# A change to a kernel

A Trainium2 kernel in raw Bass. Each change is traced through the code before it is run; then its result is given, and at the end why.

## The inputs

From the reference program:

~~~python
D_MODEL = 1024
BATCH = 1
SEQ = 512
DEPTH = 2
GRID_W = 64
CTX_LEN = 256
N_MIXERS = 2
N_HEADS = 16
QK_NOPE_DIM = 64
QK_ROPE_DIM = 32
V_HEAD_DIM = 64
Q_LORA_RANK = 512
KV_LORA_RANK = 256
ROPE_THETA = 10000.0
Q_BLOCK = 128
CONV_WIDTH = 31
N_EXPERTS = 64
TOP_K = 6
N_GROUPS = 8
TOPK_GROUPS = 4
EXPERT_DIM = 256
SHARED_DIM = 256
ROUTED_SCALE = 2.5
EXPERT_BLOCK = 128
NORM_EPS = 1e-6
kernel_name = "hybrid_mla_conformer_moe_dit"
_drawn_inputs = setup_inputs
def setup_inputs(seed: int = 0) -> dict:
    key = jax.random.key(seed)
    ks = iter(jax.random.split(key, 40))
    f32 = jnp.float32
    D = D_MODEL
    n_mla = (DEPTH + N_MIXERS - 1) // N_MIXERS
    n_conv = DEPTH // N_MIXERS
    def nrm(shape, scale):
        return jax.random.normal(next(ks), shape, f32) * scale
    def gain(shape):
        return 1.0 + nrm(shape, 0.1)
    return {
        "x": nrm((BATCH, SEQ, D), 1.0),
        "c": nrm((BATCH, D), 1.0),
        "ctx": nrm((BATCH, CTX_LEN, D), 1.0),
        "c_ctx": nrm((D,), 1.0),
        "mod_w": nrm((DEPTH, D, 6 * D), 0.5 * D ** -0.5),
        "mod_b": nrm((DEPTH, 6 * D), 0.02),
        "norm_mix_w": gain((DEPTH, D)),
        "norm_ffn_w": gain((DEPTH, D)),
        "mla_wq_a": nrm((n_mla, D, Q_LORA_RANK), D ** -0.5),
        "mla_q_norm": gain((n_mla, Q_LORA_RANK)),
        "mla_wq_b": nrm((n_mla, Q_LORA_RANK, N_HEADS * (QK_NOPE_DIM + QK_ROPE_DIM)), Q_LORA_RANK ** -0.5),
        "mla_wkv_a": nrm((n_mla, D, KV_LORA_RANK + QK_ROPE_DIM), D ** -0.5),
        "mla_kv_norm": gain((n_mla, KV_LORA_RANK)),
        "mla_wkv_b": nrm((n_mla, KV_LORA_RANK, N_HEADS * (QK_NOPE_DIM + V_HEAD_DIM)), KV_LORA_RANK ** -0.5),
        "mla_wo": nrm((n_mla, N_HEADS * V_HEAD_DIM, D), (N_HEADS * V_HEAD_DIM) ** -0.5),
        "conv_pw1_w": nrm((n_conv, D, 2 * D), D ** -0.5),
        "conv_pw1_b": nrm((n_conv, 2 * D), 0.02),
        "conv_dw_w": nrm((n_conv, CONV_WIDTH, D), CONV_WIDTH ** -0.5),
        "conv_dw_b": nrm((n_conv, D), 0.02),
        "conv_norm_w": gain((n_conv, D)),
        "conv_norm_b": nrm((n_conv, D), 0.02),
        "conv_pw2_w": nrm((n_conv, D, D), D ** -0.5),
        "conv_pw2_b": nrm((n_conv, D), 0.02),
        "router_w": nrm((DEPTH, D, N_EXPERTS), D ** -0.5),
        "router_bias": nrm((DEPTH, N_EXPERTS), 0.01),
        "exp_w1": nrm((DEPTH, N_EXPERTS, D, EXPERT_DIM), D ** -0.5),
        "exp_w3": nrm((DEPTH, N_EXPERTS, D, EXPERT_DIM), D ** -0.5),
        "exp_w2": nrm((DEPTH, N_EXPERTS, EXPERT_DIM, D), EXPERT_DIM ** -0.5),
        "shared_w1": nrm((DEPTH, D, SHARED_DIM), D ** -0.5),
        "shared_w3": nrm((DEPTH, D, SHARED_DIM), D ** -0.5),
        "shared_w2": nrm((DEPTH, SHARED_DIM, D), SHARED_DIM ** -0.5),
        "final_norm_w": gain((D,)),
    }
def setup_inputs(seed=0):
    import zlib
    import numpy as np
    out = dict(_drawn_inputs(seed))
    spreads = {}
    factors = {'conv_pw1_b': 4.622, 'conv_dw_b': 3.816, 'conv_norm_b': 4.478, 'conv_pw2_b': 3.299}
    for name, (base, spread) in spreads.items():
        noise = np.random.default_rng([zlib.crc32(name.encode()), seed]).standard_normal(out[name].shape)
        drawn = base * np.exp(spread * noise) if base else spread * noise
        out[name] = __import__('jax').numpy.asarray(drawn.astype(out[name].dtype))
    for name, factor in factors.items():
        out[name] = (out[name] * factor).astype(out[name].dtype)
    return out
~~~

## The kernel

This version passes the check below. Parts that the changes do not touch are left out, as marked.

~~~python
import concourse.bass as bass
from concourse import mybir
import numpy as np
from contextlib import ExitStack
D = 1024
T = 512
C = 256
H = 16
NOPE, ROPE, VD = 64, 32, 64
QL, KVL = 512, 256
E = 64
K = 6
# ... lines 13 to 15 left out
TAPS = 31
PAD = TAPS // 2
DC = D // 128
TT = T // 128
KEYS = C + T
# ... lines 21 to 25 left out
XMAX = T * K // 128
ROWS = 128 * (E + XMAX)
NONE = 1 << 20
SIDE_TAPS = 9
# ... lines 30 to 44 left out
def build(nc, xT_d, ctxT_d, vec_d, cst_d, mod_w, wq_a, wq_b, wkv_a, wkv_b, wo, pw1, pw2,
# ... lines 46 to 49 left out
    L = 2
# ... lines 51 to 54 left out
    with ctx:
        def sb(name, shape, dt=f32):
            return ctx.enter_context(nc.sbuf_tensor(name, shape, dt))
        def sem(name):
            return ctx.enter_context(nc.semaphore(name))
        PS = ctx.enter_context(nc.psum_tensor("PS", [128, 8 * 512], f32))
        def bank(b, n=1):
            return PS[:, b * 512:(b + n) * 512]
# ... lines 63 to 68 left out
        ring = sb("ring", [128, RING * SLOT])
        work = sb("work", [128, 12800])
# ... lines 71 to 86 left out
        unit_i = sb("unit_i", [1, XMAX + 1], i32)
        cs = sb("cs", [128, DC, 32])
        mod = [sb(f"mod{i}", [128, 6, DC, 2]) for i in range(L)]
# ... lines 90 to 94 left out
        def v(name, a=0, b=None):
            lo, hi = VEC[name]
            return vec[:, lo + a:(lo + b if b is not None else hi)]
        def k(name, a=0, b=None):
            lo, hi = CST[name]
            return cst[:, lo + a:(lo + b if b is not None else hi)]
# ... lines 101 to 107 stand in the diff
        wkva_sb = ring[:, AW + DC * QL:AW + DC * QL + DC * KVW].rearrange("p (c f) -> p c f", c=DC)
        wo_sb = ring[:, AW:AW + DC * D].rearrange("p (c f) -> p c f", c=DC)
        wqb_sb = ring[:, 0:8192].rearrange("p (c h f) -> p c h f", c=QL // 128, h=H)
# ... lines 111 to 117 stand in the diff
            return work[:, o[0] - n:o[0]]
        pT = take(2 * 6 * T).rearrange("p (h j t) -> p h j t", h=2, j=6)
        ckv = take(2 * KEYS).rearrange("p (c t) -> p c t", c=2)
        qa = take(4 * T).rearrange("p (c t) -> p c t", c=4)
        kT = [[take(KEYS) for _ in range(2)] for _ in range(2)]
# ... lines 123 to 176 left out
        cst_in, x_in, pool_cst, dve_cst, cs_rdy = (sem(n) for n in ("cst_in", "x_in", "pool_cst", "dve_cst", "cs_rdy"))
        modw_in = [sem(f"modw_in{n}") for n in range(MODBUF)]
        modrow_ps, modrow_sb, modcol_ps, mod_rdy = sem("modrow_ps"), sem("modrow_sb"), sem("modcol_ps"), sem("mod_rdy")
        sq_rdy, sq_used, rs_rdy, nrm_mul, nrm_out = (sem(n) for n in ("sq_rdy", "sq_used", "rs_rdy", "nrm_mul", "nrm_out"))
        aw_in, bw_in, wo_in = sem("aw_in"), sem("bw_in"), sem("wo_in")
        a_ps, a_ev, a_pe = sem("a_ps"), sem("a_ev"), sem("a_pe")
        lsq_rdy, lsq_used, lrs_rdy, lat_rdy = (sem(n) for n in ("lsq_rdy", "lsq_used", "lrs_rdy", "lat_rdy"))
        pj_ps, kv_ev, q_ev, q_rope = sem("pj_ps"), sem("kv_ev"), sem("q_ev"), sem("q_rope")
        s_ps, max_rdy, nmax_rdy, exp_rdy, p_rdy, pT_ps, pT_act, pT_dve, o_ps, o_ev = (
            sem(n) for n in ("s_ps", "max_rdy", "nmax_rdy", "exp_rdy", "p_rdy", "pT_ps", "pT_act", "pT_dve", "o_ps", "o_ev"))
        wo_ps, wo_ev = sem("wo_ps"), sem("wo_ev")
        std_rdy, lstd_rdy = sem("std_rdy"), sem("lstd_rdy")
        zero_out = sem("zero_out")
        den_rdy, dve_step = sem("den_rdy"), sem("dve_step")
# ... lines 191 to 197 stand in the diff
                             "score_ps", "idx_in", "cnt_ps", "nbx_rdy", "end_ps", "passed_rdy", "unit_ps", "unit_rdy", "sh_in", "xg_clr"))
        hd_out = [sem(f"hd_out{s}") for s in range(2)]
        comb_in = [sem(f"comb_in{s}") for s in range(6)]
        col_rdy, xgT_ps, xgT_ev = sem("col_rdy"), sem("xgT_ps"), sem("xgT_ev")
        xg_in = [sem(f"xg_in{s}") for s in range(2)]
        y_out = [sem(f"y_out{s}") for s in range(2)]
        hrow_ps, hrow_sb, comb_used, acc_ps, res_ev = (sem(n) for n in ("hrow_ps", "hrow_sb", "comb_used", "acc_ps", "res_ev"))
        M = []
        for i in range(L):
            m = {n: sem(f"{n}{i}") for n in (
                "up_ps", "gate_rdy", "act_rdy", "actT_ps", "actT_ev", "dn_ps", "y_ev", "t_w", "t_xg", "t_idx",
                "t_xgT_ps", "t_xgT_ev", "t_up", "t_gate", "t_act", "t_actT_ps", "t_actT_ev", "t_dn", "t_yev", "t_yout", "t_tick")}
            m["w_in"] = [sem(f"w_in{i}_{s}") for s in range(RING)]
            M.append(m)
        def jobs():
# ... lines 213 to 222 left out
                (xs, lambda c: oF[:, c, :], T, lambda c: v("fin", c, c + 1), lambda c: zero[:, 0:1], ACT.Identity),
# ... lines 224 to 229 stand in the diff
        LAT = [(1, C, [0, 1], lambda j: ckv[:, j, 0:C], "kvn"), (2, T, [3, 4], lambda j: ckv[:, j, C:KEYS], "kvn"),
               (0, T, [6, 7, 8, 9], lambda j: qa[:, j, :], "qn")]
        LSQ = [g for _, _, gs, _, _ in LAT for g in gs]
        NPAIR = H // 2
        NS = H * TT
        def pT_copy(eng, op, n, scalar):
            m, q, t = n // 8, (n // TT) % 2, n % TT
            eng.wait_ge(pT_ps, n + 1)
            if m:
                eng.wait_ge(o_ps, m)
            j0, j1 = (0, 4) if scalar else (4, 6)
            dst = pT[:, q, j0:j1, t * 128:(t + 1) * 128]
            src = bank(4, 2)[:, j0 * 128:j1 * 128].rearrange("p (j f) -> p j f", j=j1 - j0)
            if scalar:
                op(dst, src, ACT.Copy).then_inc(pT_act, 1)
            else:
                op(dst, src).then_inc(pT_dve, 1)
        block = ctx.enter_context(nc.Block())
        @block.sync
        def _(sp):
            sp.dma_start(cst[:, :], cst_d).then_inc(cst_in, 16)
# ... lines 251 to 263 stand in the diff
                sp.dma_start(bias_sb[:, :], router_bias[i].partition_broadcast(128)).then_inc(rw_in, 16)
                s = RING - 1
                sp.dma_start(w13(s)[:, 0], sh_w1[i].rearrange("(c p) f -> p c f", p=128)).then_inc(sh_in, 16)
                sp.dma_start(w13(s)[:, 1], sh_w3[i].rearrange("(c p) f -> p c f", p=128)).then_inc(sh_in, 16)
                sp.dma_start(w2(s), sh_w2[i].rearrange("(k p) d -> p k d", p=128)).then_inc(sh_in, 16)
                def expert(e, s, done):
# ... lines 270 to 275 stand in the diff
                expert(ds(RING - 1, 1), RING - 1, m["w_in"][RING - 1])
                with nc.sync.Fori(0, E // RING - 1) as g:
                    for r in range(RING):
                        sp.wait_ge(m["dn_ps"], TT + 1 + r + g * RING)
                        expert(ds(g * RING + (RING + r), 1), r, m["w_in"][r])
                sp.wait_ge(unit_rdy, i + 1)
                total = nc.sync.value_load(unit_i[0:1, XMAX:XMAX + 1], min_val=0, max_val=XMAX)
                with nc.sync.If(total > 0):
                    with nc.sync.Fori(0, total) as j:
                        sp.wait_ge(m["dn_ps"], TT + E - 3)
# ... lines 286 to 304 stand in the diff
            load_moe(1)
            sp.wait_ge(nrm_out, 8 * (J_FIN + 1))
            sp.dma_start(out, oF).then_inc(out_dn, 16)
            sp.wait_ge(out_dn, 16)
        @block.gpsimd
        def _(pool):
            nc.gpsimd.memset(ones_b[:, :], 1.0).then_inc(pool_cst, 1)
            nc.gpsimd.memset(mean_w[:, :], 1.0 / D).then_inc(pool_cst, 1)
            pool.wait_ge(cst_in, 32)
# ... lines 314 to 316 left out
            def moe(i):
# ... lines 318 to 356 left out
                total = nc.gpsimd.value_load(unit_i[0:1, XMAX:XMAX + 1], min_val=0, max_val=XMAX)
# ... lines 358 to 372 left out
                with nc.gpsimd.If(total > 0):
                    pool.wait_ge(m["t_yout"], total * 16)
# ... lines 375 to 383 left out
            for n in range(2):
                pool.dma_start(y_rows[64 * E:ROWS, :].rearrange("(u p) (a d) -> p u a d", p=128, a=2)[:, :, n, :],
                               zrow[:, :].unsqueeze(1).to_broadcast([128, E // 2 + XMAX, 512])).then_inc(zero_out, 16)
            moe(0)
            for c in range(DC):
                for q in range(1, SIDE_TAPS):
                    n = c * SIDE_TAPS + q
                    pool.wait_ge(side_mul, n + 1)
                    if q == 1:
                        if c >= 2:
                            pool.wait_ge(cv_rdy, c - 1)
                        before = tap_prod[(n - 1) % 4]
                    else:
                        pool.wait_ge(side_add, n - c - 1)
                        before = side[c % 2]
                    nc.gpsimd.tensor_tensor(side[c % 2], before, tap_prod[n % 4], ALU.add).then_inc(side_add, 1)
            moe(1)
        @block.scalar
        def _(a):
            A = nc.scalar.activation
# ... lines 404 to 417 stand in the diff
                    if n >= 2:
                        a.wait_ge(sq_used, n - 1)
                    A(sq[:, n % 2, 0:w], src(c), ACT.Square).then_inc(sq_rdy, 1)
                a.wait_ge(sq_used, 8 * (j + 1))
# ... lines 422 to 430 stand in the diff
                A(scoreT, bank(0)[0:E, :], ACT.Sigmoid).then_inc(scoreT_rdy, 1)
                for t in range(TT):
# ... lines 433 to 435 left out
                    A(yb[t % 2].rearrange("p (c q) -> p q c", c=DC),
                      bank(1 if t % 2 == 0 else 4, 2).rearrange("p (q c) -> p q c", c=DC), ACT.Copy).then_inc(hrow_sb, 1)
                    a.wait_ge(hrow_sb, t + 1 + i * TT)
                    a.dma_start(h_rows[i][t * 128:(t + 1) * 128, :], yb[t % 2]).then_inc(hd_out[t % 2], 16)
                def silu(w, b, par, big=True):
# ... lines 441 to 443 left out
                    if big:
                        A(gate[par], bank(6)[:, 0:F], ACT.Silu).then_inc(m["gate_rdy"], 1)
                    else:
                        A(gate[par][64:128], bank(6)[0:64, 0:F], ACT.Silu).then_inc(m["gate_rdy"], 1)
# ... lines 448 to 453 left out
                def store(u, wait_n, par, big):
                    a.wait_ge(m["dn_ps"], u + (TT + 1))
                    if not (isinstance(wait_n, int) and wait_n == 0):
                        a.wait_ge(y_out[par], wait_n + i * 16 * E)
                    if big:
                        A(yb[par], bank(4, 2), ACT.Copy).then_inc(m["y_ev"], 1)
                    else:
                        A(yb[par][:, 0:512], bank(4), ACT.Copy).then_inc(m["y_ev"], 1)
# ... lines 462 to 464 left out
                    for half in range(2):
                        src = yb[par][:, half * 512:(half + 1) * 512] if big else yb[par][64 * half:64 * half + 64, 0:512]
                        a.dma_start(rows[:, ds(u, 1), half * 512:(half + 1) * 512].rearrange("p e d -> p (e d)"), src)\
                         .then_inc(y_out[par], 16)
                for w in range(TT):
                    silu(w, w >= 2, w % 2)
                    if w:
                        a.wait_ge(m["dn_ps"], w)
                        A(acc[:, w - 1, :], bank(4, 2), ACT.Copy).then_inc(m["y_ev"], 1)
# ... lines 474 to 478 left out
                a.wait_ge(m["dn_ps"], TT)
                A(acc[:, TT - 1, :], bank(4, 2), ACT.Copy).then_inc(m["y_ev"], 1)
# ... lines 481 to 491 left out
                a.sem_inc(m["t_yev"], 1)
                a.wait_ge(unit_rdy, i + 1)
                total = nc.scalar.value_load(unit_i[0:1, XMAX:XMAX + 1], min_val=0, max_val=XMAX)
                with nc.scalar.If(total > 0):
                    a.wait_ge(y_out[0], 32 * E // 2 + i * 16 * E)
                    with nc.scalar.Fori(0, total) as j:
                        a.wait_ge(m["t_up"], j + 1)
                        A(gate[0], bank(6)[:, 0:F], ACT.Silu).then_inc(m["t_gate"], 1)
                        a.wait_ge(m["t_dn"], j + 2)
                        A(yb[0], bank(4, 2), ACT.Copy).then_inc(m["t_yev"], 1)
                        a.wait_ge(m["t_yev"], j + 2)
                        a.dma_start(y_rows[128 * E:ROWS, :].rearrange("(u p) d -> p u d", p=128)[:, ds(j, 1), :]
# ... lines 504 to 514 stand in the diff
                if s >= 2:
                    a.wait_ge(lsq_used, s - 1)
                if kind == "kv":
                    A(ckv[:, blk, c0:c0 + w], bank(4 + g % 4)[:, 0:w], ACT.Copy)
# ... lines 519 to 524 stand in the diff
                        if s >= len(gs):
                            a.wait_ge(lat_rdy, s + 1 - len(gs))
                        A(rs[:, 0:lw], bank(b)[:, 0:lw], ACT.Sqrt, bias=eps[:, 0:1], scale=D / (128.0 * len(gs))).then_inc(lstd_rdy, 1)
            def kv_out(m, part):
                n = 6 * m + part
                a.wait_ge(pj_ps, n + 1)
# ... lines 531 to 545 left out
            for n in range(NS):
# ... lines 547 to 550 left out
                A(P[n % 2], bank(2 * (n % 2), 2)[:, 0:KEYS], ACT.Exp, bias=smx[:, n % 4, 1:2], scale=SM_SCALE,
                  accum_out=smx[:, n % 4, 2:3]).then_inc(exp_rdy, 1)
                if m + 1 < NPAIR and i8 in (1, 2, 5, 6):
                    kv_out(m + 1, {1: 0, 2: 1, 5: 4, 6: 5}[i8])
# ... lines 555 to 566 stand in the diff
                for q in range(SIDE_TAPS):
                    n = c * SIDE_TAPS + q
                    if n >= 4:
                        a.wait_ge(side_add, (n - 4) // SIDE_TAPS * (SIDE_TAPS - 1) + max(1, (n - 4) % SIDE_TAPS))
                    at = TAPS - SIDE_TAPS + q
                    A(tap_prod[n % 4], up[c % 2][:, at:at + T], ACT.Copy, scale=v("dww", c * TAPS + at, c * TAPS + at + 1))\
                        .then_inc(side_mul, 1)
            for c in range(DC):
# ... lines 575 to 577 left out
                A(sg[c % 2], bank(2 * (c % 2) + 1), ACT.Sigmoid, bias=v("pw1b", DC + c, DC + c + 1)).then_inc(sig_rdy, 1)
# ... lines 579 to 587 left out
            norm(J_FIN)
        @block.tensor
        def _(pe):
# ... lines 591 to 616 stand in the diff
                    pe.wait_ge(rs_rdy, j)
# ... lines 618 to 626 stand in the diff
            def latent_sum(s):
                g = LSQ[s]
                b, w, gs, _, _ = [x for x in LAT if g in x[2]][0]
                pe.wait_ge(lsq_rdy, s + 1)
                mm(bank(b)[:, 0:w], mean_w[:, :], sq[:, s % 2, 0:w], start=(g == gs[0]),
                   stop=(g == gs[-1])).then_inc(lsq_used, 1)
            for g, (kind, c0, w, blk) in enumerate(AG):
                if g >= 4:
                    if AG[g - 4][0] == "pe":
                        pe.wait_ge(a_pe, (g - 4) // 3 + 1)
                    else:
                        pe.wait_ge(lsq_rdy, LSQ.index(g - 4) + 1)
                for c in range(DC):
# ... lines 640 to 643 left out
                    else:
# ... lines 645 to 650 stand in the diff
            def project(m, part):
# ... lines 652 to 673 left out
                else:
                    for j in (range(4) if part == 4 else range(4, 6)):
                        for c in range(2):
                            last = mm(bank(7 if part == 4 else 6)[:, (j % 4) * 128:(j % 4) * 128 + 128],
                                      ckv[:, c, j * 128:(j + 1) * 128], wkvb_sb[:, c, 2 * m + 1, :],
                                      start=(c == 0), stop=(c == 1))
                last.then_inc(pj_ps, 1)
            def scores(n):
# ... lines 682 to 687 stand in the diff
                    last = mm(bank(2 * (n % 2), 2)[:, c0:c0 + w], qT[m % 2][q][0:96, t * 128:(t + 1) * 128],
                              kT[m % 2][q][0:96, c0:c0 + w], start=True, stop=True)
# ... lines 690 to 698 left out
            pe.wait_ge(lat_rdy, 8)
# ... lines 700 to 705 stand in the diff
                if n + 1 < NS:
                    scores(n + 1)
                if m + 1 < NPAIR and i8 < 6:
                    project(m + 1, i8)
                turn(n)
                if i8 == 7:
                    pe.wait_ge(pT_act, n + 1)
                    pe.wait_ge(pT_dve, n + 1)
                    pe.wait_ge(kv_ev, 4 * min(m + 2, NPAIR))
                    for j in range(6):
                        for q in range(2):
                            last = mm(bank(6)[64 * q:64 * q + 64, :], vv[m % 2][:, j, 64 * q:64 * q + 64], pT[:, q, j, :],
                                      start=(j == 0), stop=(j == 5), tile_position=(0, 64 * q), skip_group_check=True)
                    last.then_inc(o_ps, 1)
# ... lines 720 to 725 stand in the diff
                    last = mm(bank(n % 2), wo_sb[:, c, n * 128:(n + 1) * 128], oT[:, c, :], start=(c == 0), stop=(c == DC - 1))
                last.then_inc(wo_ps, 1)
            def moe(i):
                m = M[i]
# ... lines 730 to 738 left out
                for t in range(TT):
                    if t >= 2:
                        pe.wait_ge(hrow_sb, t - 1 + i * TT)
# ... lines 742 to 747 stand in the diff
                        last = mm(bank(3)[:, t * E:(t + 1) * E], upper_b[:, :] if s == t else ones_b[:, :],
                                  chosen_b[:, s * E:(s + 1) * E], start=(s == 0), stop=(s == t))
                last.then_inc(pos_ps, 1)
                for t in range(TT):
                    last = mm(bank(0)[0:E, 0:1], chosen_b[:, t * E:(t + 1) * E], ones_b[:, 0:1], start=(t == 0), stop=(t == TT - 1))
# ... lines 753 to 757 left out
                mm(bank(3)[:, TT * E:(TT + 1) * E], extra_b[:, :], upper_b[0:E, 0:E], start=True, stop=True).then_inc(end_ps, 1)
                pe.wait_ge(passed_rdy, i + 1)
                mm(bank(0)[0:1, 16:16 + XMAX], ones_b[0:E, 0:1], passed_b[:, :], start=True, stop=True)
                mm(bank(0)[0:1, 128:129], extra_b[:, 0:1], ones_b[0:E, 0:1], start=True, stop=True).then_inc(unit_ps, 1)
# ... lines 762 to 800 left out
                def down(w, par, s, big=True):
                    pe.wait_ge(m["actT_ev"], w + 1)
                    pe.wait_ge(m["y_ev"], w)
                    (down_mm if big else down_small)(par, s).then_inc(m["dn_ps"], 1)
# ... lines 805 to 808 left out
                def turn_rows(u, n_in, par):
# ... lines 810 to 815 stand in the diff
                    up(w, lambda c, w=w: hM[:, c, w * 128:(w + 1) * 128], RING - 1)
# ... lines 817 to 820 left out
                pe.sem_inc(m["t_dn"], 1)
                pe.sem_inc(m["t_xgT_ps"], 1)
# ... lines 823 to 844 left out
                total = nc.tensor.value_load(unit_i[0:1, XMAX:XMAX + 1], min_val=0, max_val=XMAX)
                with nc.tensor.If(total > 0):
                    with nc.tensor.Fori(0, total) as j:
# ... lines 848 to 857 left out
                        down_mm(0, 0).then_inc(m["t_dn"], 1)
                pe.wait_ge(comb_used, TT * K + i * TT * K)
                for c in range(DC):
                    if c >= 2:
                        pe.wait_ge(res_ev, c - 1 + i * DC)
                    for t in range(TT):
# ... lines 864 to 877 stand in the diff
                for half in range(2):
                    for kk in range(DC):
                        last = mm(bank(2 * (c % 2) + half), pw1_sb[:, kk, half * D + c * 128:half * D + (c + 1) * 128], hM[:, kk, :],
# ... lines 881 to 899 left out
        def _(dve):
            V = nc.vector
            step = [0]
            def link(ins):
                step[0] += 1
                ins.then_inc(dve_step, 1)
                dve.wait_ge(dve_step, step[0])
            V.memset(cs[:, :, :], 0.0)
# ... lines 908 to 921 stand in the diff
                last.then_inc(mod_rdy, 1)
            def norm(j):
                src, dst, w, sc, sh, fn = JOBS[j]
                dve.wait_ge(std_rdy, j + 1)
                V.reciprocal(rs[:, 0:w], rs[:, 0:w]).then_inc(rs_rdy, 1)
# ... lines 927 to 936 stand in the diff
                for b_ in range(2):
                    last = V.tensor_copy(kT[a_][b_][64:96, 0:C], bank(4 + 2)[0:ROPE, 0:C])
            last.then_inc(a_pe, 1)
            rope_x = bank(4 + 5 % 4)
            dve.wait_ge(a_ps, 6)
            V.tensor_tensor(rope_t[0][0:32, :], rope_x[0:32, :], k("rope")[0:32, :], ALU.mult)
            link(V.tensor_tensor(rope_t[1][0:32, :], rope_x[32:64, :], k("rope")[32:64, :], ALU.mult))
            for a_ in range(2):
                for b_ in range(2):
                    last = V.tensor_tensor(kT[a_][b_][64:96, C:KEYS], rope_t[0][0:32, :], rope_t[1][0:32, :], ALU.add)
            last.then_inc(a_pe, 1)
            for J, (b, w, gs, lat, gain) in enumerate(LAT):
                dve.wait_ge(lstd_rdy, J + 1)
                V.reciprocal(rs[:, 0:w], rs[:, 0:w]).then_inc(lrs_rdy, 1)
                dve.wait_ge(lrs_rdy, J + 1)
                for j in range(len(gs)):
                    V.scalar_tensor_tensor(lat(j), lat(j), v(gain, j, j + 1), rs[:, 0:w], ALU.mult, ALU.mult).then_inc(lat_rdy, 1)
            dve.wait_ge(lat_rdy, 8)
            def q_out(m, q):
                b = bank(7 if q == 0 else 6)
                dve.wait_ge(pj_ps, 6 * m + 3 + q)
                dve.wait_ge(q_ev, 2 * m + q)
                dst = qT[m % 2][q]
                V.tensor_copy(dst[0:64, :], b[0:64, :])
                V.tensor_tensor(rope_t[0][64:96, :], b[64:96, :], k("rope")[64:96, :], ALU.mult)
                V.tensor_tensor(rope_t[1][64:96, :], b[96:128, :], k("rope")[96:128, :], ALU.mult).then_inc(q_rope, 1)
                dve.wait_ge(q_rope, 2 * m + q + 1)
# ... lines 964 to 969 stand in the diff
                    dve.wait_ge(p_rdy, n - 3)
                V.tensor_reduce(smx[:, n % 4, 0:1], bank(2 * (n % 2), 2)[:, 0:KEYS], AX.X, ALU.max).then_inc(max_rdy, 1)
                dve.wait_ge(max_rdy, n + 1)
                V.tensor_scalar(smx[:, n % 4, 1:2], smx[:, n % 4, 0:1], -SM_SCALE, None, ALU.mult).then_inc(nmax_rdy, 1)
            def divide(n):
# ... lines 975 to 977 left out
                V.tensor_scalar(P[n % 2], P[n % 2], smx[:, n % 4, 0:1], None, ALU.mult).then_inc(p_rdy, 1)
            top_score(0)
            for n in range(NS):
# ... lines 981 to 984 left out
                if m + 1 < NPAIR and i8 in (3, 4):
                    q_out(m + 1, i8 - 3)
                if i8 == 0 and m:
# ... lines 988 to 993 stand in the diff
                dve.wait_ge(wo_ps, n + 1)
                V.scalar_tensor_tensor(xT[:, n, :], bank(n % 2), mod[0][:, 2, n, 0:1], xT[:, n, :], ALU.mult, ALU.add).then_inc(wo_ev, 1)
            dve.wait_ge(wo_ev, DC)
            norm(J_FFN0)
            def moe(i):
# ... lines 999 to 1031 left out
                    last = V.tensor_tensor(hot4[:, q], k("iota").unsqueeze(1).to_broadcast([128, TT, E]),
                                           topi[:, q:8 * TT:8].unsqueeze(2).to_broadcast([128, TT, E]), ALU.is_equal)
# ... lines 1034 to 1039 stand in the diff
                link(V.tensor_reduce(wsum, wk.rearrange("p (k t) -> p t k", k=K), AX.X, ALU.add))
                link(V.reciprocal(wsum, wsum))
                link(V.scalar_tensor_tensor(wk.rearrange("p (k t) -> p k t", k=K), wk.rearrange("p (k t) -> p k t", k=K), ROUTED,
                                            wsum.unsqueeze(1).to_broadcast([128, K, TT]), ALU.mult, ALU.mult))
# ... lines 1044 to 1052 left out
                V.tensor_scalar(passed_b[:, :], k("iota")[0:E, 0:XMAX], nbx[0:E, 0:1], None, ALU.is_ge).then_inc(passed_rdy, 1)
# ... lines 1054 to 1066 left out
                V.tensor_copy(unit_i[0:1, XMAX:XMAX + 1], bank(0)[0:1, 128:129]).then_inc(unit_rdy, 1)
# ... lines 1068 to 1108 left out
                total = nc.vector.value_load(unit_i[0:1, XMAX:XMAX + 1], min_val=0, max_val=XMAX)
                with nc.vector.If(total > 0):
                    dve.wait_ge(m["up_ps"], TT + E - 1)
                    with nc.vector.Fori(0, total) as j:
# ... lines 1113 to 1115 left out
                        V.tensor_tensor(act[0], gate[0], bank(6)[:, F:2 * F], ALU.mult).then_inc(m["t_act"], 1)
# ... lines 1117 to 1119 left out
                for n in range(TT * K):
# ... lines 1121 to 1124 left out
                    V.scalar_tensor_tensor(acc[:, t, :], comb[n % 6], wk[:, q * TT + t:q * TT + t + 1], acc[:, t, :],
                                           ALU.mult, ALU.add).then_inc(comb_used, 1)
                for c in range(DC):
                    dve.wait_ge(acc_ps, c + 1 + i * DC)
                    V.scalar_tensor_tensor(xT[:, c, :], bank(c % 2), mod[i][:, 5, c, 0:1], xT[:, c, :], ALU.mult, ALU.add)\
# ... lines 1130 to 1136 stand in the diff
                V.memset(up[n][:, PAD + T:PT_], 0.0).then_inc(pad_rdy, 1)
            dve.wait_ge(pad_rdy, 2)
            for c in range(DC):
# ... lines 1140 to 1142 left out
                V.scalar_tensor_tensor(up[c % 2][:, PAD:PAD + T], bank(2 * (c % 2)), v("pw1b", c, c + 1), sg[c % 2],
                                       ALU.add, ALU.mult).then_inc(u_rdy, 1)
# ... lines 1145 to 1150 left out
                V.tensor_tensor(conv[:, c, :], conv[:, c, :], side[c % 2], ALU.add).then_inc(cv_rdy, 1)
# ... lines 1152 to 1157 left out
            for c in range(DC):
                dve.wait_ge(pw2_ps, c + 1)
                link(V.tensor_scalar(tmp[c % 2], bank(c % 2), v("pw2b", c, c + 1), mod[1][:, 2, c, 0:1], ALU.add, ALU.mult))
                V.tensor_tensor(xT[:, c, :], xT[:, c, :], tmp[c % 2], ALU.add).then_inc(pw2_ev, 1)
# ... lines 1162 to 1174 left out
    put("before", np.tile((np.arange(G)[None, :] < np.arange(G)[:, None]).reshape(1, -1), (128, 1)))
# ... lines 1176 to 1221 left out
~~~

## The check

Each version is built for the chip and then run in the instruction-level simulator with its race detector on. The run must end, and the outputs must be finite and agree with the reference within bounds. A version can fail by a data race, a semaphore race, a deadlock, NaN or inf, wrong values, a read of memory that it has not written, or a refusal by the build. The simulator fills memory that was never written with NaN and refuses most reads of bytes that still belong to an earlier tile. The race detector takes semaphore waits and drains, with what follows from them, as order. Queue order serves between TensorE's matmuls and transposes, except in the row-tile case below; on another engine it does not order a compute instruction's write after an earlier compute instruction's read, whatever the distance. It also counts as data races, when nothing orders them, two engines on one PSUM bank and 32-partition quadrant, reads included; two matmuls from different row tiles of one tiling mode into one bank and quadrant; and two Pool instructions in which different Q7 cores both read or both write the same 16 partitions, the cores being counted from each operand's start partition. A wait on an engine's compute instruction covers its earlier compute instructions. Most reads of SBUF or PSUM bytes last written under another tensor's name are refused, padding included.

## Change 1, to the kernel above

~~~diff
--- before.py
+++ after.py
@@ -101,7 +101,7 @@
         ident = k("ident")
         MODBUF = 4
         mw = [ring[:, n * DC * 512:(n + 1) * DC * 512].rearrange("p (c f) -> p c f", c=DC) for n in range(MODBUF)]
-        mrow = [work[:, n * 512:(n + 1) * 512] for n in range(2)]
+        mrow = [work[:, n * 512:(n + 1) * 512] for n in range(12)]
         AW = 2 * 8192
         wqa_sb = ring[:, AW:AW + DC * QL].rearrange("p (c f) -> p c f", c=DC)
         KVW = KVL + 2 * ROPE
@@ -111,7 +111,7 @@
         wkvb_sb = ring[:, 8192:12288].rearrange("p (c h f) -> p c h f", c=KVL // 128, h=H)
         P = [ring[:, 12288 + n * KEYS:12288 + (n + 1) * KEYS] for n in range(2)]
         rope_t = [ring[:, 13824 + n * 512:13824 + (n + 1) * 512] for n in range(2)]
-        ctxT = work[:, 1024:1024 + DC * C].rearrange("p (c t) -> p c t", c=DC)
+        ctxT = work[:, 4096:4096 + DC * C].rearrange("p (c t) -> p c t", c=DC)
         o = [0]
         def take(n):
             o[0] += n
@@ -191,7 +191,7 @@
         pw_in, glu_ps, sig_rdy, u_rdy, side_mul, side_add, cv_rdy, mean_ps, cent_rdy, pw2_ps, pw2_ev, pad_rdy = (
             sem(n) for n in ("pw_in", "glu_ps", "sig_rdy", "u_rdy", "side_mul", "side_add", "cv_rdy", "mean_ps",
                              "cent_rdy", "pw2_ps", "pw2_ev", "pad_rdy"))
-        out_dn = sem("out_dn")
+        out_dn, ring_free = sem("out_dn"), sem("ring_free")
         (rw_in, logit_ps, scoreT_rdy, chosen_rdy, pos_ps, rows_rdy, none_rdy, none_set, slots_set,
          score_ps, idx_in, cnt_ps, nbx_rdy, end_ps, passed_rdy, unit_ps, unit_rdy, sh_in, xg_clr) = (
             sem(n) for n in ("rw_in", "logit_ps", "scoreT_rdy", "chosen_rdy", "pos_ps", "rows_rdy", "none_rdy", "none_set", "slots_set",
@@ -224,6 +224,8 @@
             ]
         JOBS = jobs()
         J_CTX, J_X, J_FFN0, J_MIX1, J_LN, J_FFN1, J_FIN = range(7)
+        ROW_BANK = [n % 2 for n in range(4)] + [3] * 8 + [(2, 4, 5, 6)[n % 4] for n in range(12)]
+        COL_BANK = [2] * 4 + [3] * 8 + [7] * 12
         NB = 3
         AG = [("kv", 0, C, 0), ("kv", 0, C, 1), ("pe", 0, C, 2), ("kv", C, T, 0), ("kv", C, T, 1), ("pe", C, T, 2)] + \
              [("q", C, T, m) for m in range(QL // 128)]
@@ -251,13 +253,12 @@
             sp.dma_start(vec[:, :], vec_d).then_inc(cst_in, 16)
             sp.dma_start(xT[:, :, :], xT_d).then_inc(x_in, 16)
             sp.dma_start(ctxT, ctxT_d).then_inc(x_in, 16)
-            def load_mod(i):
-                for j in range(12):
-                    n = 12 * i + j
-                    if j >= MODBUF:
-                        sp.wait_ge(modrow_ps, n - MODBUF + 1)
-                    sp.dma_start(mw[n % MODBUF], mod_w[i, :, j * 512:(j + 1) * 512].rearrange("(c p) f -> p c f", p=128))\
-                      .then_inc(modw_in[n % MODBUF], 16)
+            def load_mod(n):
+                if n % 12 >= MODBUF:
+                    sp.wait_ge(modrow_ps, n - MODBUF + 1)
+                j = n % 12
+                sp.dma_start(mw[n % MODBUF], mod_w[n // 12, :, j * 512:(j + 1) * 512].rearrange("(c p) f -> p c f", p=128))\
+                  .then_inc(modw_in[n % MODBUF], 16)
             def load_moe(i):
                 m = M[i]
                 sp.dma_start(rw_sb, router_w[i].rearrange("(c p) e -> p c e", p=128)).then_inc(rw_in, 16)
@@ -270,6 +271,8 @@
                     sp.dma_start(w13(s)[:, 0], exp_w1[i, e].rearrange("o (p c) f -> p (o c) f", c=DC)).then_inc(done, 16)
                     sp.dma_start(w13(s)[:, 1], exp_w3[i, e].rearrange("o (p c) f -> p (o c) f", c=DC)).then_inc(done, 16)
                     sp.dma_start(w2(s), exp_w2[i, e].rearrange("o (k p) d -> p (o k) d", p=128)).then_inc(done, 16)
+                if i == 0:
+                    sp.wait_ge(modrow_ps, 24)
                 for u in range(RING - 1):
                     expert(ds(u, 1), u, m["w_in"][u])
                 sp.wait_ge(m["dn_ps"], TT)
@@ -286,19 +289,30 @@
                         sp.wait_ge(m["t_dn"], j + 1)
                         e = nc.sync.value_load(unit_i[0:1, ds(j, 1)], min_val=0, max_val=E - 1)
                         expert(ds(e, 1), 0, m["t_w"])
-            load_mod(0)
+            for n in range(MODBUF):
+                load_mod(n)
             sp.dma_start(wqa_sb, wq_a.rearrange("(c p) f -> p c f", p=128)).then_inc(aw_in, 16)
             sp.dma_start(wkva_sb, wkv_a.rearrange("(c p) f -> p c f", p=128)).then_inc(aw_in, 16)
+            for n in range(MODBUF, 12):
+                load_mod(n)
             sp.wait_ge(modrow_ps, 12)
             sp.dma_start(wqb_sb, wq_b.rearrange("(c p) (h f) -> p c h f", p=128, h=H)).then_inc(bw_in, 16)
             sp.dma_start(wkvb_sb, wkv_b.rearrange("(c p) (h f) -> p c h f", p=128, h=H)).then_inc(bw_in, 16)
             sp.wait_ge(a_ps, len(AG))
             sp.dma_start(wo_sb, wo.rearrange("(c p) f -> p c f", p=128)).then_inc(wo_in, 16)
+            sp.wait_ge(pj_ps, 6 * NPAIR)
+            for n in range(12, 15):
+                load_mod(n)
+            sp.wait_ge(o_ps, NPAIR)
+            for n in range(15, 24):
+                load_mod(n)
             sp.wait_ge(wo_ps, DC)
             load_moe(0)
-            sp.wait_ge(acc_ps, DC)
-            load_mod(1)
-            sp.wait_ge(modrow_ps, 24)
+            sp.wait_ge(M[0]["dn_ps"], TT + E)
+            total = nc.sync.value_load(unit_i[0:1, XMAX:XMAX + 1], min_val=0, max_val=XMAX)
+            with nc.sync.If(total > 0):
+                sp.wait_ge(M[0]["t_dn"], total + 1)
+                sp.sem_inc(ring_free, 1)
             sp.dma_start(pw1_sb, pw1.rearrange("(c p) f -> p c f", p=128)).then_inc(pw_in, 16)
             sp.dma_start(pw2_sb, pw2.rearrange("(c p) f -> p c f", p=128)).then_inc(pw_in, 16)
             sp.wait_ge(pw2_ps, DC)
@@ -404,14 +418,10 @@
             a.wait_ge(cst_in, 32)
             a.wait_ge(dve_cst, 1)
             A(cs[:, :, 0:2], v("c").rearrange("p (c w) -> p c w", w=2), ACT.Silu).then_inc(cs_rdy, 1)
-            def mod_rows(i):
-                for j in range(12):
-                    n = 12 * i + j
-                    a.wait_ge(modrow_ps, n + 1)
-                    if n >= 2:
-                        a.wait_ge(modcol_ps, n - 1)
-                    A(mrow[n % 2], bank(n % 2), ACT.Copy).then_inc(modrow_sb, 1)
-            def norm(j):
+            def mod_row(n):
+                a.wait_ge(modrow_ps, n + 1)
+                A(mrow[n % 12], bank(ROW_BANK[n]), ACT.Copy).then_inc(modrow_sb, 1)
+            def norm_sum(j):
                 src, dst, w, sc, sh, fn = JOBS[j]
                 for c in range(DC):
                     n = 8 * j + c
@@ -422,9 +432,14 @@
                 if j:
                     a.wait_ge(nrm_mul, 8 * j)
                 A(rs[:, 0:w], bank(NB)[:, 0:w], ACT.Sqrt, bias=eps[:, 0:1]).then_inc(std_rdy, 1)
+            def norm_apply(j):
+                src, dst, w, sc, sh, fn = JOBS[j]
                 for c in range(DC):
                     a.wait_ge(nrm_mul, 8 * j + c + 1)
                     A(dst(c), dst(c), fn, bias=sh(c), scale=sc(c)).then_inc(nrm_out, 1)
+            def norm(j):
+                norm_sum(j)
+                norm_apply(j)
             def moe(i):
                 m = M[i]
                 a.wait_ge(logit_ps, i + 1)
@@ -504,11 +519,14 @@
                                     .rearrange("p u d -> p (u d)"), yb[0]).then_inc(m["t_yout"], 16)
                         a.wait_ge(m["t_yout"], j * 16 + 16)
                         A(tick[0:1, i:i + 1], zero[0:1, 0:1], ACT.Copy).then_inc(m["t_tick"], 1)
-            mod_rows(0)
             a.wait_ge(x_in, 32)
+            norm_sum(J_CTX)
+            norm_sum(J_X)
+            for n in range(4):
+                mod_row(n)
             a.wait_ge(mod_rdy, 1)
-            norm(J_CTX)
-            norm(J_X)
+            norm_apply(J_CTX)
+            norm_apply(J_X)
             for s, g in enumerate(LSQ):
                 kind, c0, w, blk = AG[g]
                 a.wait_ge(a_ps, g + 1)
@@ -519,6 +537,7 @@
                 else:
                     A(qa[:, blk, :], bank(4 + g % 4), ACT.Copy)
                 A(sq[:, s % 2, 0:w], bank(4 + g % 4)[:, 0:w], ACT.Square).then_inc(lsq_rdy, 1)
+                mod_row(4 + s)
                 for b, lw, gs, _, _ in LAT:
                     if g == gs[-1]:
                         a.wait_ge(lsq_used, s + 1)
@@ -555,12 +574,16 @@
                 if n >= 1:
                     pT_copy(a, A, n - 1, True)
             pT_copy(a, A, NS - 1, True)
+            for n in range(12, 20):
+                mod_row(n)
             a.wait_ge(wo_ev, DC)
+            a.wait_ge(mod_rdy, 2)
             norm(J_FFN0)
+            for n in range(20, 24):
+                mod_row(n)
             moe(0)
-            mod_rows(1)
             a.wait_ge(res_ev, DC)
-            a.wait_ge(mod_rdy, 2)
+            a.wait_ge(mod_rdy, 3)
             norm(J_MIX1)
             def side_taps(c):
                 a.wait_ge(u_rdy, c + 1)
@@ -591,26 +614,22 @@
             mm, tr = nc.tensor.matmul, nc.tensor.transpose
             pe.wait_ge(pool_cst, 5)
             pe.wait_ge(cs_rdy, 1)
-            def mod_cols(i):
-                def columns(n):
-                    pe.wait_ge(modrow_sb, n + 1)
-                    for q in range(4):
-                        at = 2 * (4 * (n % 12) + q)
-                        last = mm(bank(2)[:, at:at + 2], mrow[n % 2][:, 128 * q:128 * q + 128], k("sel"), start=True, stop=True)
-                    last.then_inc(modcol_ps, 1)
-                for j in range(12):
-                    n = 12 * i + j
-                    pe.wait_ge(modw_in[n % MODBUF], 16 * (n // MODBUF + 1))
-                    if n >= 2:
-                        pe.wait_ge(modrow_sb, n - 1)
-                    for c in range(DC):
-                        t = c % 4
-                        last = mm(bank(n % 2)[32 * t:32 * t + 32, :], cs[:, c, :], mw[n % MODBUF][:, c, :],
-                                  start=(c < 4), stop=(c >= 4), tile_position=(0, 32 * t), skip_group_check=True)
-                    last.then_inc(modrow_ps, 1)
-                    if j:
-                        columns(n - 1)
-                columns(12 * i + 11)
+            def mod_columns(n):
+                pe.wait_ge(modrow_sb, n + 1)
+                for q in range(4):
+                    at = 2 * (4 * (n % 12) + q)
+                    last = mm(bank(COL_BANK[n])[:, at:at + 2], mrow[n % 12][:, 128 * q:128 * q + 128], k("sel"), start=True, stop=True)
+                last.then_inc(modcol_ps, 1)
+            def mod_chunk(n):
+                pe.wait_ge(modw_in[n % MODBUF], 16 * (n // MODBUF + 1))
+                before = [j for j in range(n) if ROW_BANK[j] == ROW_BANK[n]]
+                if before:
+                    pe.wait_ge(modrow_sb, before[-1] + 1)
+                for c in range(DC):
+                    t = c % 4
+                    last = mm(bank(ROW_BANK[n])[32 * t:32 * t + 32, :], cs[:, c, :], mw[n % MODBUF][:, c, :],
+                              start=(c < 4), stop=(c >= 4), tile_position=(0, 32 * t), skip_group_check=True)
+                last.then_inc(modrow_ps, 1)
             def norm(j):
                 src, dst, w, sc, sh, fn = JOBS[j]
                 if j:
@@ -618,9 +637,12 @@
                 for c in range(DC):
                     pe.wait_ge(sq_rdy, 8 * j + c + 1)
                     mm(bank(NB)[:, 0:w], mean_w[:, :], sq[:, c % 2, 0:w], start=(c == 0), stop=(c == DC - 1)).then_inc(sq_used, 1)
-            mod_cols(0)
             norm(J_CTX)
             norm(J_X)
+            for n in range(4):
+                mod_chunk(n)
+            for n in range(4):
+                mod_columns(n)
             pe.wait_ge(nrm_out, 16)
             pe.wait_ge(aw_in, 32)
             pe.wait_ge(rs_rdy, 2)
@@ -645,6 +667,8 @@
                         lhs, M_ = wkva_sb[:, c, KVL:KVW], 2 * ROPE
                     last = mm(bank(4 + g % 4)[0:M_, 0:w], lhs, hA[:, c, c0:c0 + w], start=(c == 0), stop=(c == DC - 1))
                 last.then_inc(a_ps, 1)
+                if g in LSQ:
+                    mod_chunk(4 + LSQ.index(g))
                 if g >= 1 and g - 1 in LSQ:
                     latent_sum(LSQ.index(g - 1))
             latent_sum(len(LSQ) - 1)
@@ -682,6 +706,8 @@
                 m, q, t = n // 8, (n // TT) % 2, n % TT
                 pe.wait_ge(kv_ev, 4 * m + 2)
                 pe.wait_ge(q_ev, 2 * m + 1 + q)
+                if n == 1:
+                    pe.wait_ge(mod_rdy, 2)
                 if n >= 2:
                     pe.wait_ge(exp_rdy, n - 1)
                 for c0, w in ((0, 512), (512, 256)):
@@ -700,6 +726,8 @@
             pe.wait_ge(bw_in, 32)
             for part in range(6):
                 project(0, part)
+            for n in range(4, 12):
+                mod_columns(n)
             scores(0)
             for n in range(NS):
                 m, i8 = n // 8, n % 8
@@ -720,6 +748,7 @@
             pe.wait_ge(o_ev, NPAIR)
             pe.wait_ge(wo_in, 16)
             for n in range(DC):
+                mod_chunk(12 + n)
                 if n >= 2:
                     pe.wait_ge(wo_ev, n - 1)
                 for c in range(DC):
@@ -742,6 +771,9 @@
                     for c in range(DC):
                         last = tr(bank(1 if t % 2 == 0 else 4, 2)[:, c * 128:(c + 1) * 128], hM[:, c, t * 128:(t + 1) * 128], ident)
                     last.then_inc(hrow_ps, 1)
+                if i == 0:
+                    for n in range(20, 24):
+                        mod_columns(n)
                 pe.wait_ge(chosen_rdy, i + 1)
                 for t in range(TT):
                     for s in range(t + 1):
@@ -810,6 +842,8 @@
                     pe.wait_ge(xg_in[par], n_in + i * 8 * E)
                     pe.wait_ge(xgT_ev, u + i * E)
                     rows_tr(par).then_inc(xgT_ps, 1)
+                if i == 0:
+                    pe.wait_ge(mod_rdy, 3)
                 pe.wait_ge(sh_in, 48 * (i + 1))
                 pe.wait_ge(hrow_sb, TT + i * TT)
                 for w in range(TT):
@@ -864,14 +898,16 @@
                         last = tr(bank(c % 2)[:, t * 128:(t + 1) * 128], acc[:, t, c * 128:(c + 1) * 128], ident)
                     last.then_inc(acc_ps, 1)
             norm(J_FFN0)
+            for n in range(20, 24):
+                mod_chunk(n)
+            for n in range(12, 20):
+                mod_columns(n)
             pe.wait_ge(nrm_out, 8 * (J_FFN0 + 1))
             moe(0)
             pe.wait_ge(res_ev, DC)
-            mod_cols(1)
             norm(J_MIX1)
             pe.wait_ge(nrm_out, 8 * (J_MIX1 + 1))
             pe.wait_ge(pw_in, 32)
-            pe.wait_ge(mod_rdy, 2)
             for c in range(DC):
                 if c >= 2:
                     pe.wait_ge(u_rdy, c - 1)
@@ -908,14 +944,14 @@
             V.memset(eps[:, :], EPS)
             V.memset(zrow[:, :], 0.0)
             V.memset(zero[:, :], 0.0).then_inc(dve_cst, 1)
-            def mod_out(i):
-                dve.wait_ge(cst_in, 32)
-                dve.wait_ge(modcol_ps, 12 * (i + 1))
+            def mod_out(i, columns, b, p0, p1, gains):
+                dve.wait_ge(modcol_ps, columns)
                 for w in range(2):
-                    last = V.tensor_tensor(mod[i][:, :, :, w].rearrange("p s c -> p (s c)"), bank(2)[:, w:96:2],
-                                           v("modb", 48 * i, 48 * i + 48), ALU.add)
+                    last = V.tensor_tensor(mod[i][:, p0:p1, :, w].rearrange("p s c -> p (s c)"),
+                                           bank(b)[:, 2 * DC * p0 + w:2 * DC * p1:2],
+                                           v("modb", 48 * i + DC * p0, 48 * i + DC * p1), ALU.add)
                 link(last)
-                for n, g in ((0, "nmix"), (1, "nffn")):
+                for n, g in gains:
                     for w in range(2):
                         last = V.scalar_tensor_tensor(modA[i][:, n, :, w], mod[i][:, 3 * n + 1, :, w], 1.0,
                                                       v(g, DC * i, DC * i + DC), ALU.add, ALU.mult)
@@ -927,10 +963,11 @@
                 dve.wait_ge(rs_rdy, j + 1)
                 for c in range(DC):
                     V.tensor_tensor(dst(c), src(c), rs[:, 0:w], ALU.mult).then_inc(nrm_mul, 1)
-            mod_out(0)
+            dve.wait_ge(cst_in, 32)
             dve.wait_ge(x_in, 32)
             norm(J_CTX)
             norm(J_X)
+            mod_out(0, 4, COL_BANK[0], 0, 2, [(0, "nmix")])
             dve.wait_ge(nrm_out, 16)
             dve.wait_ge(a_ps, 3)
             for a_ in range(2):
@@ -964,6 +1001,7 @@
                 V.tensor_tensor(dst[64:96, :], rope_t[0][64:96, :], rope_t[1][64:96, :], ALU.add).then_inc(q_ev, 1)
             q_out(0, 0)
             q_out(0, 1)
+            mod_out(0, 12, COL_BANK[4], 2, 6, [(1, "nffn")])
             def top_score(n):
                 dve.wait_ge(s_ps, n + 1)
                 if n >= 4:
@@ -988,6 +1026,7 @@
                     dve.wait_ge(o_ps, m)
                     V.tensor_copy(oT[:, m - 1, :], bank(6)).then_inc(o_ev, 1)
                 pT_copy(dve, V.tensor_copy, n, False)
+            dve.wait_ge(mod_rdy, 2)
             dve.wait_ge(o_ps, NPAIR)
             V.tensor_copy(oT[:, NPAIR - 1, :], bank(6)).then_inc(o_ev, 1)
             for n in range(DC):
@@ -1034,6 +1073,8 @@
                 link(last)
                 link(V.tensor_reduce(cmpb, hot.rearrange("p (k x) -> p x k", k=K), AX.X, ALU.add))
                 V.tensor_copy(chosen_b[:, :], cmpb).then_inc(chosen_rdy, 1)
+                if i == 0:
+                    mod_out(1, 24, COL_BANK[12], 0, 6, [(0, "nmix"), (1, "nffn")])
                 hot3, prod3 = hot.rearrange("p (k x) -> p k x", k=K), prod.rearrange("p (k x) -> p k x", k=K)
                 link(V.tensor_tensor(prod3, hot3, score.unsqueeze(1).to_broadcast([128, K, TE]), ALU.mult))
                 link(V.tensor_reduce(wk, prod.rearrange("p (n e) -> p n e", e=E), AX.X, ALU.add))
@@ -1130,7 +1171,6 @@
                         .then_inc(res_ev, 1)
                 dve.wait_ge(res_ev, DC + i * DC)
             moe(0)
-            mod_out(1)
             norm(J_MIX1)
             for n in range(2):
                 V.memset(up[n][:, 0:PAD], 0.0)
~~~

### Trace

1. The diff, in order.
 - `mrow` grows from 2 to 12 rows, work 0:6144. `ctxT` moves to work 4096:6144.
 - `ring_free` is a new semaphore. `ROW_BANK` and `COL_BANK` choose PSUM banks per chunk.
 - SP: `load_mod(n)` works one chunk at a time. Layer 0 chunks 4..11 load after the wqa/wkva loads are issued, layer 1 chunks load around the end of attention, `load_moe(0)` waits `modrow_ps` 24, and pw1/pw2 load after `dn_ps`/`t_dn`.
 - ACT: `norm` is split into sum and apply. `mod_row` calls are spread over the stretch between the first two norms' sums and applies, the latent loop, the end of attention, and after J_FFN0.
 - PE: `mod_chunk` and `mod_columns` are spread likewise, with `mod_rdy` waits at `scores(1)` and before the MoE up phase.
 - DVE: `mod_out` has three calls (banks 2, 3, 7), the first after both norms, the second after `q_out(0, 1)`, the third in `moe(0)`.

2. `mrow` against `ctxT`. Rows 8..11 cover work 4096:6144. `mod_row(8)` runs after `norm_apply`, which waits every `nrm_mul` of J_CTX and J_X, so DVE has finished reading `ctxT`, and ACT's own Squares were consumed through `sq_used`. Rows 0..3 end at 2048 and miss `ctxT`. No overlap in time.

3. First banks. Chunks 0..3 use banks 0,1,0,1; chunk 2 waits `modrow_sb` 1 and chunk 3 waits 2. Columns 0..3 fill bank 2 columns 0..31, and `mod_out(0, 4, 2, 0, 2)` reads 0..31, which is 2*8*2. PE passes `nrm_out` 16 only after `mod_rdy` 1, so the latent sums in banks 0, 1, 2 come after these readers.

4. Chunks 4..11 in bank 3. Chunk 4 has no earlier chunk in bank 3, but PE has passed `nrm_out` 16, which follows ACT's Sqrt of J_X. Chunk 5 waits `modrow_sb` 5, chunk 11 waits 11. `mod_columns(4)` writes bank 3 after `lat_rdy` 8; that follows the last `lstd_rdy`, which ACT issues after `mod_row(11)`. `scores(1)` takes banks 2 and 3 after `mod_rdy` 2. Bank order holds.

5. Could the interleave deadlock? ACT at s=3 (g=4) needs `modrow_ps` 8 from chunk 7, which needs `modrow_sb` 7 from s=2. It then needs `lsq_used` 4, given at g=5, and `lat_rdy` 2, which needs DVE past `a_ps` 6, also given at g=5. Chunk 8 at g=6 needs `modrow_sb` 8, incremented before that Sqrt. Progress continues.

6. Which ring bytes are live while chunks 4..11 load? `mw[n]` is `ring[:, n * DC * 512:(n + 1) * DC * 512]`: slot 0 is 0:4096, slot 1 4096:8192, slot 2 8192:12288, slot 3 12288:16384. wqa and wkva start at 16384 and miss them. wqb and wkvb wait `modrow_ps` 12 before taking 0:12288. A tenant of slot 3 is `rope_t = ring[:, 13824 + n * 512: ...]`, at 13824:14848, beside `P`.

7. Who touches `rope_t` in this phase? DVE does, for the key rope:
 `dve.wait_ge(a_ps, 6)`, then `V.tensor_tensor(rope_t[0][0:32, :], ...)`, `link(V.tensor_tensor(rope_t[1][0:32, :], ...))`, then four adds that read both into `kT`. Earlier, all twelve layer 0 chunks had finished before any projection: PE ran `mod_cols(0)` whole before the AG loop, so slot 3 was dead by `a_ps` 6. That order is removed here.

8. Slot 3 by hand. Chunk 3: read before the AG loop. Chunk 7: load waits `modrow_ps` 4; PE reads it at g=4 (`LSQ.index(4)` is 3), so before group 5 and `a_ps` 6. DVE's write is ordered after that read. Chunk 11: `load_mod(11)` waits `modrow_ps` 11-4+1 = 8, reached by chunk 7 at g=4. PE then reads chunk 11 at g=9 after `modw_in[3]` reaches 48.

9. Is anything ordering DVE's `rope_t` accesses against the DMA of chunk 11? DVE starts at `a_ps` 6 (g=5), and SP may start the DMA from `modrow_ps` 8 (g=4). SP's chain there is `modrow_ps` 5, 6, 7, 8 and never a DVE result. DVE's chain before those instructions is `nrm_out` 16, `a_ps` 3, `a_ps` 6, and never `modw_in` or `modrow_ps` 12. The adds increment `a_pe`, which PE waits before g=9's group, but the DMA was already allowed to be issued. Partitions 0:32, columns 13824:14848 are written by both. Nothing closes it: the DMA may overwrite the rope products before the adds, or DVE may overwrite mod_w data that PE reads as chunk 11. The Trainium skill's DMA page gives the completion semaphore as the ordering a kernel author has, and none is used here by DVE.

10. Later places. Chunks 12..14 wait `pj_ps` 48, freeing slots 0..2; chunk 15 waits `o_ps` 8, which frees P and `rope_t`. Chunks 12..19 use banks 2, 4, 5, 6 after `o_ev` and the pT waits. Hrow transposes reuse banks 2, 4, 5 after the score transposes, which must already have used `scoreT`, made by ACT after `mod_row(23)`. Bank 7 is read before `mod_rdy` 3, which PE waits for before up. Where MoE scratch, `comb` and `rw_sb` lie is in lines left out, so nothing is claimed on them. `ring_free` has no waiter.

11. Weighing. The waits of the mod pipeline and the banks hold. The access that fails is the DMA of layer 0 chunk 11 into ring 12288:16384 against DVE's key rope scratch at 13824:14848. It lacks order on every schedule, and occurs early in the run, before any output could be compared. The forecast is a data race reported by the detector; wrong values would only be its consequence.

Verdict before the run: it fails with a data race (chance of passing: 4 in 100).

### Result

The version failed with a data race.

~~~text
RaceCondition: Single-core race (core 0)
WRITE(ring) without proper synchronization with prior op WRITE(ring) that updates modw_in3 to 48, but this WRITE only waited on modw_in3 >= 32. The prior op is SDMA packets on HWDGE queue of SP (qSPDynamicHW) engines 0,1,2,3,4,5,6,7,8,9,10,11,12,13,14,15 (#17 on engine 0).
Prior Instruction I-77 :  SP DMACopy wait:S[modrow_ps]>=8 out=[dt.float32@ring_set+12288:[[24576, 128], [512, 8], [1, 512]]] in=[dt.float32@in_4_set+5632:[[6144, 128], [786432, 8], [1, 512]]] queue=qSPDynamicHW mode=Copy oob_is_err=True cce_op=AluOpType.bypass single_packet=False ant_dge_precooked=True  update:S[modw_in3]+=16
Current Instruction I-7932 : DVE TensorTensor wait:S[a_ps]>=6 out=[dt.float32@ring_set+13824:[[24576, 32], [1, 512]]] in=[dt.float32@PS_set+2560:[[4096, 32], [1, 512]], dt.float32@cst_set+454:[[966, 32], [1, 512]]] op=AluOpType.mult 
~~~

## Trying a fix

Step 9 found this race: I-77 is chunk 11's load (`modrow_ps` 8, `modw_in3` to 48), and I-7932 is the first `rope_t` product on DVE (`a_ps` 6). The load must follow the adds counted by `a_pe` 2; making DVE wait for chunk 11 would deadlock.

~~~diff
--- before.py
+++ after.py
@@ -295,4 +295,6 @@
             sp.dma_start(wkva_sb, wkv_a.rearrange("(c p) f -> p c f", p=128)).then_inc(aw_in, 16)
             for n in range(MODBUF, 12):
+                if n == 11:
+                    sp.wait_ge(a_pe, 2)
                 load_mod(n)
             sp.wait_ge(modrow_ps, 12)
~~~

`a_pe` 2 follows every key rope access, so the load comes after them. It depends on group 5 and chunk 7, not on chunk 11, so no cycle forms. PE reads chunk 11 before the query projections let DVE use `rope_t` again. The remaining risk lies in left-out lines: the hrow transposes against banks 2, 4 and 5, MoE scratch against `mrow`, and whatever the earlier pw1 load may overwrite. Chance of passing: 77 in 100.

The patched version passed the check.

The run confirms that ordering chunk 11's load after `a_pe` 2 removes the reported race without a deadlock; the patched version was not run on a chip. It cures the fault and gives up only that load's possible overlap with the key rope work. In the cause, "must follow" is too strong: rope scratch outside slot 3 would also do. The deadlock named there holds for a DVE wait on PE's read of chunk 11 (`modrow_ps` 12). A wait on `modw_in[3]` 48 alone would not deadlock, but it would let DVE's products overwrite the landed `mod_w` values before that read. `ring_free` still has no waiter, a surplus semaphore rather than a race.

## Why change 1 failed

A DMA into scratch is ordered against a use of the scratch when it is issued after that use is known complete, or when the use comes only after the DMA's full completion count and its reader; that count is what the skill's DMA page gives as proof of landed data. Before the change `mod_cols(0)` finished all twelve chunks before the first projection. On a chip (not run) the DMA may overwrite the products, or DVE the `mod_w` values that PE reads.

The trace in hindsight. The forecast was right, and step 9 decided it, on the numbers of steps 7 and 8.

Step 9 is false in two phrases. "never `modw_in`": `a_ps` 6 follows PE's wait on `modw_in[3]` 32 for chunk 7; only 48 is missing. "never a DVE result": `modrow_ps` 5 to 8 follow PE's wait on `nrm_out` 16, which needs DVE's `nrm_mul` and `mod_rdy` 1; what is missing is the rope products and the adds that read them.

Step 10's "must already have used `scoreT`" rests on left-out lines. The pass of the patched version shows that the first fault hid no second failure of this check, in those lines or in the MoE scratch that step 10 left open.

To carry over. When weight loads that used to finish before a phase are spread into it, list every scratch view over their buffer slots, and check against each load into those bytes that each use of the scratch by compute instructions, from its first write to its last read, is ordered after that load's full completion count and its reader, or before that load is issued.
